# A change to a kernel

A Trainium2 kernel in raw Bass. Each change is traced through the code before it is run; then its result is given, and at the end why.

## The inputs

From the reference program:

~~~python
D_MODEL = 1024
BATCH = 1
SEQ = 256
DEPTH = 1
DEC_BATCH = 8
DEC_SEQ = 8
PAST_LEN = 2048
PAGE_SIZE = 128
D_MIX = D_MODEL
CONV_W = D_MIX // 2
CONV_GROUPS = 8
CONV_K = 3
LRU_W = D_MIX - CONV_W
LRU_HEADS = 8
LRU_HEAD_DIM = LRU_W // LRU_HEADS
LRU_CONV_K = 4
LRU_C = 8.0
N_EXPERTS = 32
TOP_K = 4
D_FF = D_MODEL
SWIGLU_LIMIT = 7.0
SWIGLU_ALPHA = 1.702
MOE_BLOCK = 128
LN_EPS = 1e-5
RMS_EPS = 1e-6
DEEPNORM_ALPHA = (2.0 * DEPTH) ** 0.25
DEEPNORM_BETA = (8.0 * DEPTH) ** -0.25
IN_COLS = 3 * CONV_W + 2 * LRU_W
kernel_name = "hybrid_conv_rglru_moe_decoder_step"
~~~

The reference program's inputs, by name, type and shape:

~~~text
x_prompt: float32 [1, 256, 1024]
x_sample: float32 [8, 8, 1024]
state_conv_a: float32 [1, 8, 2, 512]
state_conv_b: float32 [1, 8, 3, 512]
state_lru_h: float32 [1, 8, 512]
w_in: float32 [1, 1024, 2560]
conv_a_w: float32 [1, 3, 512]
conv_b_w: float32 [1, 4, 512]
conv_b_b: float32 [1, 512]
lru_wa: float32 [1, 8, 64, 64]
lru_ba: float32 [1, 512]
lru_wi: float32 [1, 8, 64, 64]
lru_bi: float32 [1, 512]
lru_lambda: float32 [1, 512]
gn_a: float32 [1, 512]
gn_b: float32 [1, 512]
w_out: float32 [1, 1024, 1024]
ln1_g: float32 [1, 1024]
ln1_b: float32 [1, 1024]
router_w: float32 [1, 1024, 32]
router_b: float32 [1, 32]
exp_w_gate: float32 [1, 32, 1024, 1024]
exp_b_gate: float32 [1, 32, 1024]
exp_w_up: float32 [1, 32, 1024, 1024]
exp_b_up: float32 [1, 32, 1024]
exp_w_down: float32 [1, 32, 1024, 1024]
exp_b_down: float32 [1, 32, 1024]
ln2_g: float32 [1, 1024]
ln2_b: float32 [1, 1024]
~~~

## The kernel

This version passes the check below. Parts that the changes do not touch are left out, as marked.

~~~python
import itertools
import math
from contextlib import ExitStack
import concourse.bass as bass
from concourse import mybir
P = 128
D = 1024
CH = D // P
SEQ = 256
NB, DS = 8, 8
T = SEQ + NB * DS
TILES = [(0, 128), (128, 128), (256, 64)]
# ... lines 13 to 19 left out
NE, TOPK = 32, 4
UT = 64
MAXU = NE + T * TOPK // UT
TABW = MAXU + 2
HALF = D // 2
SLOTW = 4 * D
# ... lines 26 to 28 left out
LN_EPS, RMS_EPS = 1e-5, 1e-6
# ... lines 30 to 43 left out
PRIOR = [0, 0, 0, 3, 2, 2]
FIRST_BANKS = (4, 5, 6, 7)
NORM_ORDER = (0, 2, 1)
GI = 4 + 128
BIAS_AFTER = 20
EARLY, LATE, LATER_BY = slice(2, 10), slice(10, 18), 8
# ... lines 50 to 52 left out
def hybrid_layer(nc, a):
# ... lines 54 to 56 left out
    with ExitStack() as ctx:
# ... lines 58 to 61 left out
        ring = sb("ring", [P, NSLOT, SLOTW])
        late_pad = sb("late_pad", [P, SLOTW])
        x = late_pad[:, 0:3 * D].rearrange("p (t n) -> p t n", n=D)
        ln_g = late_pad[:, 3 * D:4 * D]
# ... lines 66 to 78 left out
        gate_slot = sb("gate_slot", [P, 1])
        bias_parts = sb("bias_parts", [3 * NE, 2, D], bf16)
# ... lines 81 to 88 left out
        ln_b = sb("ln_b", [P, D])
        stats = sb("stats", [P, 3, 12])
        mean_var = sb("mean_var", [P, 3, 2])
        rstd = sb("rstd", [P, 3])
        shift = sb("shift", [P, 3])
# ... lines 94 to 96 left out
        AREA = 4 * SLOTW
        area = sb("area", [P, AREA])
        at = [0]
        def carve(parts, *dims):
            n = math.prod(dims)
            v = area[0:parts, at[0]:at[0] + n]
# ... lines 103 to 110 left out
        mult = carve(P, CT, OW)
        gate_c = carve(P, CT, T)
        gl = carve(P, CT, T)
        tmp = carve(P, CT, OW)
        conv_a = mult
        conv_gained = drive
        plain_a = decay
        params = carve(ROWS, CW)
        chan = carve(P, CT, CHAN)
        lam8 = carve(P, 2, CT)
        small = carve(P, 8, CT)
        wa_bd = carve(P, CT, P)
        wi_bd = carve(P, CT, P)
        sq_sum = carve(P, 2, T)
        mixT = sb("mixT", [P, CH, T])
        rms = sb("rms", [P, 6])[:, :]
# ... lines 127 to 134 stand in the diff
        gates_T = ln_b[:, HALF + HALF // 2:HALF + HALF // 2 + P + UT]
        down_bias = ln_b[:, 0:HALF]
        y_least = ln_b[:, HALF:HALF + HALF // 2].bitcast(bf16)
        area, AREA = unit_area, 4 * HALF
        at[0] = 0
        logit_part = carve(P, 3, P)
        replaced = carve(P, 3, NE + 8 - TOPK)
        top_v = carve(P, 3, 8)
        exps = carve(P, 3, NE)
        gsum = carve(P, 6)
        gained_w = carve(P, CH, NE)
        shifted_w = logit_part[:, 0:2, :].rearrange("p t (a e) -> p (t a) e", e=NE)
        const_part = carve(P, 2 * NE)
# ... lines 148 to 162 left out
        hTu, hid, sig, y_most = (unit_area[:, i * HALF:(i + 1) * HALF] for i in range(4))
        spread_last, y_last = y_most[:, 0:3 * GI - UT], sig
        y_parts = [y_most.bitcast(bf16)[:, 0:HALF], y_most.bitcast(bf16)[:, HALF:], y_least]
        rests = [unit_area[:, 0:D], unit_area[:, D:2 * D]]
        xT_flat = xT[:, :, :].rearrange("p c t -> p (c t)")
        mixT_flat = mixT[:, :, :].rearrange("p c t -> p (c t)")
        x_parts = [xT_flat[:, k * HALF:(k + 1) * HALF].bitcast(bf16) for k in range(5)] + \
            [mixT_flat[:, k * HALF:(k + 1) * HALF].bitcast(bf16) for k in range(3)]
        x_rows = mixT_flat[:, 3 * HALF:4 * HALF]
        xTu = mixT_flat[:, 4 * HALF:5 * HALF]
        states_out = mixT_flat[0:OUTS, 0:CW]
        bias_raw = mixT_flat[0:3 * NE, 0:2 * D].rearrange("p (m n) -> p m n", m=2)
# ... lines 175 to 177 left out
        bank = [ctx.enter_context(nc.psum_tensor(f"bank{i}", [P, 512], fp32)) for i in range(8)]
        S = {n: sem(n) for n in (
            "params_in gatew_in router_in ln1_in ln2_in "
            "ident_ok four_ok consts_ok pads_ok bd_zero hist_ok "
            "xt_psum xt_dve xt_act chan_psum chan_ok lam_dve lam_act lam_ok "
            "proj_done xl_ok gl_ok c_ok bank_dve plain_ok xc_ok gates_psum sig_ok gelu_in gelu_t ath_ok one_m mult_ok "
            "x_scaled h_ok sqb_ok rmsb_psum rmsb_in rmsb_ok yb_ok conv_ok gained_ok squared sqa_ok rmsa_psum rmsa_in rmsa_ok "
            "cv_ok states_ok states_psum states_sb states_dma "
            "lru_psum lru_left out_psum resid_ok chunks_used var_ok rstd_ok shift_ok norm_ok "
            "x1t_psum x1t_act part_psum part_ok logit_psum top_ok exp_ok chosen_ok rank_psum "
            "expert_col_ok expert_psum tab_ok bias_in bias_split gu_bias_used down_bias_in gates_T_psum gates_T_ok "
            "hi_ok rest_ok mid_ok low_zero parts_ok "
            "sel_ok "
# ... lines 191 to 197 stand in the diff
        arrived = [sem(f"arrived{c}") for c in range(CH)]
        piece_in = {3: {0: arrived[0], 3: arrived[1]}, 5: {0: arrived[2], 3: arrived[3]}}
        first_pieces_in = [arrived[4], arrived[5]]
        half_used = [sem(f"half_used{m}") for m in range(3)]
        product_done = ["gate_done", "up_done", "y_done"]
        block = ctx.enter_context(nc.Block())
        w_in_v = a["w_in"][0].rearrange("(c p) n -> p c n", p=P)
        w_out_v = a["w_out"][0].rearrange("(c p) n -> p c n", p=P)
        experts = [a["exp_w_gate"][0], a["exp_w_up"][0], a["exp_w_down"][0]]
        biases = [a["exp_b_gate"][0], a["exp_b_up"][0], a["exp_b_down"][0]]
        def slot_src(s, e):
            m = experts[s // 2]
            rows = m[e, (s % 2) * HALF:(s % 2 + 1) * HALF, :] if isinstance(e, int) else \
                m[bass.ds(e, 1), (s % 2) * HALF:(s % 2 + 1) * HALF, :].rearrange("o k n -> (o k) n")
            return rows.rearrange("(p c) n -> p (c n)", p=P)
        def pad_of(e, s):
            return pads[(NSLOT * (e - 1) + s - DIRECT) % len(pads)]
        def slot(s):
            return ring[:, s, :].rearrange("p (c n) -> p c n", n=D)
        def logits(t):
            return bank[LOGIT_BANKS[t]][:, 0:NE + 8 - TOPK]
        def sum_bank(t, h_):
            b = bank[SUM_BANKS[t][h_]]
            return b[:, :] if t < 2 else b[UT * h_:UT * h_ + UT, :]
# ... lines 222 to 225 left out
        def _(sp):
# ... lines 227 to 229 left out
            for i, (g, s) in enumerate(IN_GROUPS[:3]):
                group = ring[:, s, :].rearrange("p (c n) -> p c n", n=CW)
                if i == 0:
                    for c in range(CH):
                        sp.dma_start(group[:, c, :], w_in_v[:, c, g * CW:(g + 1) * CW])\
                            .then_inc(arrived[c] if c < CH - 1 else slot_loaded[s], 16)
# ... lines 236 to 238 left out
                sp.dma_start(group, w_in_v[:, :, g * CW:(g + 1) * CW]).then_inc(slot_loaded[s], 16)
# ... lines 240 to 248 left out
            for s in range(3):
                sp.dma_start(ring[:, s, :], slot_src(s, 0)).then_inc(slot_loaded[s], 16)
            sp.dma_start(router_w[:, :, :], a["router_w"][0].rearrange("(c p) e -> p c e", p=P))\
                .then_inc(S["router_in"], 16)
            sp.dma_start(router_b[:, :], a["router_b"].partition_broadcast(P).rearrange("p o n -> p (o n)"))\
                .then_inc(S["router_in"], 16)
            for v, name in ((ln_g, "ln1_g"), (ln_b, "ln1_b")):
                sp.dma_start(v[:, :], a[name].partition_broadcast(P).rearrange("p o n -> p (o n)"))\
                    .then_inc(S["ln1_in"], 16)
            for i, (g, s) in enumerate(IN_GROUPS[3:]):
                sp.wait_ge(S["proj_done"], CT * (i + 1))
                sp.dma_start(ring[:, s, :].rearrange("p (c n) -> p c n", n=CW),
                             w_in_v[:, :, g * CW:(g + 1) * CW]).then_inc(slot_loaded[s], 16)
            sp.wait_ge(S["proj_done"], 3 * CT)
            sp.dma_start(slot(5), w_out_v[:, CT:CH, :]).then_inc(slot_loaded[5], 16)
            sp.wait_ge(S["proj_done"], 4 * CT)
            sp.dma_start(slot(3), w_out_v[:, 0:CT, :]).then_inc(slot_loaded[3], 16)
            sp.wait_ge(S["proj_done"], 5 * CT)
            sp.dma_start(ring[:, 4, :], slot_src(4, 0)).then_inc(slot_loaded[4], 16)
# ... lines 268 to 273 left out
            for s, done, n in ((5, "lru_psum", 3), (3, "out_psum", 4)):
                sp.wait_ge(S[done], n)
                sp.dma_start(ring[:, s, :], slot_src(s, 0)).then_inc(slot_loaded[s], 16)
# ... lines 277 to 287 left out
            for g in range(4):
                h_ = g % 2
                sp.dma_start(down_bias[g * NE:(g + 1) * NE, :], a["exp_b_down"][0][:, h_ * HALF:(h_ + 1) * HALF])\
                    .then_inc(S["down_bias_in"], 16)
            def pad_load(s, e, dst, expert):
                if s < NSLOT - 1:
                    sp.wait_ge(slot_loaded[s + 1], e * 16 + 16 * PRIOR[s + 1])
                else:
                    sp.wait_ge(slot_loaded[0], e * 16 + 16)
                sp.sem_inc(S["sp_step"], 1)
# ... lines 298 to 302 left out
            for s, done in ((0, half_used[0]), (1, S["gate_done"])):
                pieces = [p for p in FIRST_PIECES if p[0] == s]
                for _, c, end in pieces:
                    i = FIRST_PIECES.index((s, c, end))
                    sp.wait_ge(S["chunks_used"], used * len(FIRST_PIECES) + i)
                    sp.sem_inc(S["sp_step"], 1)
                    sp.dma_start(ring[:, s, c * D:end * D], slot_src(s, 1)[:, c * D:end * D])\
                        .then_inc(first_pieces_in[s], 16)
                sp.wait_ge(done, used)
                sp.sem_inc(S["sp_step"], 1)
                sp.dma_start(ring[:, s, end * D:], slot_src(s, 1)[:, end * D:]).then_inc(first_pieces_in[s], 16)
            sp.wait_ge(first_pieces_in[0], 64)
            sp.sem_inc(slot_loaded[0], 16)
            sp.wait_ge(S["seeded"], 6)
            sp.wait_ge(S["parts_ok"], 3)
            sp.dma_start(pad_of(2, 0), slot_src(0, second)).then_inc(pad_loaded[0], 16)
            sp.wait_ge(first_pieces_in[1], 48)
            sp.sem_inc(slot_loaded[1], 16)
            for s in range(1, NSLOT):
                pad_load(s, 2, pad_of(2, s), second)
            with sp.Fori(3, LOOP_END, len(pads)) as e:
                for k in range(len(pads)):
                    expert = sp.value_load(expert_at[0:1, bass.ds(e + k, 1)], min_val=0, max_val=NE - 1)
                    for s in range(NSLOT):
                        pad_load(s, e + k, pad_of(3 + k, s), expert)
            for last in range(LOOP_END, NE - 2):
                for s in range(NSLOT):
# ... lines 330 to 335 stand in the diff
                sp.sem_inc(S["sp_step"], 1)
                if e < NE - 1 or s not in piece_in:
                    sp.dma_start(ring[:, s, :], slot_src(s, e)).then_inc(slot_loaded[s], 16)
                    continue
# ... lines 340 to 353 stand in the diff
                sp.sem_inc(slot_loaded[s], 16)
# ... lines 355 to 361 stand in the diff
                    sp.dma_start(dst, src).then_inc(S["out_dma"], 16)
            sp.wait_ge(S["out_dma"], 96)
            sp.wait_ge(S["states_dma"], 96)
        @block.gpsimd
        def _(pool):
            g = nc.gpsimd
            step = [0]
            def settle(ins):
                step[0] += 1
                ins.then_inc(S["pool_step"], 1)
                pool.wait_ge(S["pool_step"], step[0])
            settle(g.memset(ident[:, :], 0.0))
            g.affine_select(out=ident[:, :], in_=ident[:, :], compare_op=ALU.not_equal, fill=1.0, base=0,
# ... lines 375 to 396 left out
            samples = slice(S0, FW)
# ... lines 398 to 428 left out
            g.tensor_tensor(x[0:UT, 2, :], x[0:UT, 2, :], ln_b[0:UT, :], ALU.add).then_inc(x1_ok[2], 1)
            pool.wait_ge(x1_ok[2], 1)
            pool.wait_ge(S["norm_ok"], 2)
            settle(g.tensor_tensor(x[:, 1, 0:HALF], x[:, 1, 0:HALF], ln_g[:, 0:HALF], ALU.mult))
            g.tensor_tensor(x[:, 1, 0:HALF], x[:, 1, 0:HALF], ln_b[:, 0:HALF], ALU.add).then_inc(x1_ok[1], 1)
# ... lines 434 to 439 left out
            def move_pads(e, before, src, slots=range(NSLOT)):
                used = pool.value_load(units_through[0:1, before], min_val=1, max_val=MAXU)
                freed = (half_used[0], S["gate_done"], half_used[1], S["up_done"], half_used[2], S["y_done"])
                for s in slots:
                    pool.wait_ge(pad_loaded[s], (e - (s < DIRECT)) * 16)
                    pool.wait_ge(freed[s], used)
                    pool.sem_inc(S["pool_step"], 1)
                    if s > slots[0] or s == 0:
                        before_it = (s - 1) % NSLOT
                        pool.wait_ge(slot_loaded[before_it], (e - (s == 0)) * 16 + 16 * (PRIOR[before_it] + 1))
                        pool.sem_inc(S["pool_step"], 1)
                    for c in range(3):
                        g.tensor_copy(ring[:, s, c * D:(c + 1) * D], src(s)[:, c * D:(c + 1) * D])
                    g.tensor_copy(ring[:, s, 3 * D:], src(s)[:, 3 * D:]).then_inc(slot_loaded[s], 16)
            move_pads(1, slice(0, 1), lambda s: pad_of(1, s), range(DIRECT, NSLOT))
            move_pads(2, slice(1, 2), lambda s: pad_of(2, s))
            with pool.Fori(3, LOOP_END, len(pads)) as e:
                for k in range(len(pads)):
# ... lines 458 to 470 stand in the diff
            step = [0]
            def settle(ins):
                step[0] += 1
                ins.then_inc(S["act_step"], 1)
                act.wait_ge(S["act_step"], step[0])
            for row, name, n in ((ROW_WA, "conv_a_w", 3), (ROW_WB, "conv_b_w", 4)):
                act.dma_start(params[row:row + n, :], a[name][0]).then_inc(S["params_in"], 16)
            for row, name in ((ROW_CB, "conv_b_b"), (ROW_BA, "lru_ba"), (ROW_BI, "lru_bi"), (ROW_LAM, "lru_lambda"),
                              (ROW_GA, "gn_a"), (ROW_GB, "gn_b")):
                act.dma_start(params[row:row + 1, :], a[name]).then_inc(S["params_in"], 16)
            act.dma_start(params[ROW_SA:ROW_SB, :], a["state_conv_a"][0].rearrange("b k c -> (b k) c"))\
                .then_inc(S["params_in"], 16)
            act.dma_start(params[ROW_SB:ROW_H0, :], a["state_conv_b"][0].rearrange("b k c -> (b k) c"))\
# ... lines 484 to 497 left out
            s_.activation(small[:, 1, :], small[:, 0, :], ACT.Exp, scale=-1.0).then_inc(S["lam_act"], 1)
# ... lines 499 to 508 left out
            def gate_sigmoids(j):
                act.wait_ge(S["gates_psum"], j + 1)
                s_.activation(decay[:, j, :], bank[4][:, 0:OW], ACT.Sigmoid, bias=chan[:, j, ROW_BA:ROW_BA + 1])
                s_.activation(drive[:, j, :], bank[5][:, 0:OW], ACT.Sigmoid, bias=chan[:, j, ROW_BI:ROW_BI + 1])\
# ... lines 513 to 518 left out
            s_.activation(tmp[:, :, 0:T], tmp[:, :, 0:T], ACT.Tanh, scale=GELU_B).then_inc(S["gelu_t"], 1)
            act.wait_ge(S["lam_ok"], 1)
            act.wait_ge(S["sig_ok"], CT)
            for j in range(CT):
                settle(s_.activation(mult[:, j, :], decay[:, j, :], ACT.Tanh, scale=lam8[:, 1, j:j + 1]))
                s_.activation(decay[:, j, :], decay[:, j, :], ACT.Exp, scale=lam8[:, 0, j:j + 1])\
                    .then_inc(S["ath_ok"], 1)
            act.wait_ge(S["one_m"], 1)
            s_.activation(mult, mult, ACT.Sqrt).then_inc(S["mult_ok"], 1)
            act.wait_ge(S["xt_psum"], 3)
            for t, (t0, n) in enumerate(TILES):
                last = s_.mul(x[0:n, t, :], x[0:n, t, :], ALPHA)
            last.then_inc(S["x_scaled"], 1)
            act.wait_ge(S["sqb_ok"], 1)
            for j in range(CT):
                last = s_.mul(mixT[:, CT + j, :], mixT[:, CT + j, :], chan[:, j, ROW_GB:ROW_GB + 1])
            last.then_inc(S["yb_ok"], 1)
            for j in range(CT):
                act.wait_ge(S["conv_ok"], j + 1)
                s_.mul(conv_gained[:, j, :], conv_a[:, j, :], chan[:, j, ROW_GA:ROW_GA + 1])\
                    .then_inc(S["gained_ok"], 1)
            act.wait_ge(S["rmsb_in"], 1)
            s_.activation(rms[:, 0:2], rms[:, 0:2], ACT.Sqrt)
            s_.activation(rms[0:UT, 2:3], rms[0:UT, 2:3], ACT.Sqrt).then_inc(S["rmsb_ok"], 1)
# ... lines 543 to 545 left out
            s_.activation(rms[:, 3:5], rms[:, 3:5], ACT.Sqrt)
            s_.activation(rms[0:UT, 5:6], rms[0:UT, 5:6], ACT.Sqrt).then_inc(S["rmsa_ok"], 1)
# ... lines 548 to 559 left out
            def root(t):
                n = TILES[t][1]
                act.wait_ge(S["var_ok"], NORM_ORDER.index(t) + 1)
                s_.activation(rstd[0:n, t:t + 1], rstd[0:n, t:t + 1], ACT.Sqrt).then_inc(S["rstd_ok"], 1)
            def normed(t, cols):
                n = TILES[t][1]
                act.wait_ge(S["shift_ok"], NORM_ORDER.index(t) + 1)
                s_.activation(x[0:n, t, cols], x[0:n, t, cols], ACT.Identity, bias=shift[0:n, t:t + 1],
                              scale=rstd[0:n, t:t + 1]).then_inc(S["norm_ok"], 1)
# ... lines 569 to 574 left out
            normed(2, slice(0, D))
# ... lines 576 to 581 left out
            normed(1, slice(0, HALF))
            for i, t in enumerate(NORM_ORDER):
# ... lines 584 to 586 left out
                s_.activation(exps[:, t, :], logits(t)[:, 0:NE], ACT.Exp, bias=gsum[:, t:t + 1])\
# ... lines 588 to 607 left out
            for t in range(2):
                for h_ in range(2):
                    s_.mul(sum_bank(t, h_), x[:, t, h_ * HALF:(h_ + 1) * HALF], ALPHA).then_inc(S["seeded"], 1)
            act.wait_ge(S["gates_T_psum"], 1)
            for g in range(4):
                rows = slice(g * NE, (g + 1) * NE)
                t = g // 2
                if t == 0:
                    s_.copy(gates_T[rows, P:], bank[3][0:NE, 2 * P:T])
                last = s_.copy(gates_T[rows, 0:P], bank[3][0:NE, t * P:(t + 1) * P])
            last.then_inc(S["gates_T_ok"], 1)
            act.wait_ge(S["tab_ok"], 1)
            n_last = act.value_load(last_unit[0:1, 0:1], min_val=NE - 1, max_val=MAXU - 1)
            def unit(u, more_to_come):
                act.wait_ge(S["gate_free"], u + 1)
                s_.activation(sig, bank[0][:, :], ACT.Sigmoid, scale=SWISH).then_inc(S["sig_done"], 1)
                if more_to_come:
                    act.wait_ge(S["gathered"], u + 2)
                    s_.copy(x_rows, bank[3][:, :]).then_inc(S["rows_ok"], 1)
                act.wait_ge(S["hu_psum"], u + 1)
                s_.copy(hTu, bank[1][:, :]).then_inc(S["hu_ok"], 1)
                if more_to_come:
                    act.wait_ge(S["xu_psum"], u + 2)
                    s_.copy(xTu, bank[3][:, :]).then_inc(S["xu_ok"], 1)
                act.wait_ge(S["spread_psum"], u + 1)
                s_.copy(spread.rearrange("p t n -> p (t n)")[:, 0:3 * GI - UT] if more_to_come else spread_last,
                        bank[0][:, 0:3 * GI - UT]).then_inc(S["spread_ok"], 1)
# ... lines 635 to 641 stand in the diff
                s_.copy(y_parts[1], bank[1][:, :]).then_inc(S["y_mid_ok"], 1)
# ... lines 643 to 656 stand in the diff
        @block.vector
        def _(dve):
            v = nc.vector
            step = [0]
            def settle(ins):
                step[0] += 1
                ins.then_inc(S["dve_step"], 1)
                dve.wait_ge(S["dve_step"], step[0])
            v.memset(wa_bd, 0.0)
            v.memset(wi_bd, 0.0).then_inc(S["bd_zero"], 1)
            v.memset(xl_pad[:, :, 0:HIST], 0.0)
            v.memset(cv_pad[:, :, 0:HIST], 0.0)
            v.memset(cv_pad[:, :, S0:FW].rearrange("p c (b s) -> p c b s", s=SEG)[:, :, :, 0], 0.0)\
# ... lines 670 to 689 left out
            v.tensor_scalar(w, q, 1.0, None, ALU.add).then_inc(S["lam_dve"], 1)
            dve.wait_ge(S["lam_dve"], 2)
            settle(v.tensor_scalar(d, w, -1.0, None, ALU.add))
            settle(v.tensor_scalar(rec, d, 1e-30, None, ALU.max))
            settle(v.reciprocal(rec, rec))
# ... lines 695 to 699 left out
            settle(v.tensor_tensor(res, res, extra, ALU.add))
            settle(v.tensor_scalar(extra, lam, -1.0, 0.0, ALU.mult, ALU.max))
            settle(v.tensor_tensor(res, res, extra, ALU.add))
# ... lines 703 to 706 left out
            for j in range(CT):
                dve.wait_ge(S["xl_ok"], j + 1)
                settle(v.tensor_scalar(xc[:, j, :], xl_pad[:, j, 0:OW], chan[:, j, ROW_WB:ROW_WB + 1],
                                       chan[:, j, ROW_CB:ROW_CB + 1], ALU.mult, ALU.add))
                for k in range(1, 4):
                    last = v.scalar_tensor_tensor(xc[:, j, :], xl_pad[:, j, k:k + OW],
                                                  chan[:, j, ROW_WB + k:ROW_WB + k + 1], xc[:, j, :],
                                                  ALU.mult, ALU.add)
# ... lines 715 to 719 left out
            settle(v.tensor_tensor(bias_raw[0:2 * NE], bias_raw[0:2 * NE], bias_parts[0:2 * NE], ALU.subtract))
            settle(v.tensor_copy(bias_parts[0:2 * NE], bias_raw[0:2 * NE]))
            v.tensor_tensor(bias_parts[0:NE], bias_raw[0:NE], bias_parts[0:NE], ALU.subtract)\
# ... lines 723 to 727 left out
            settle(v.tensor_scalar(arg, arg, GELU_A, 1.0, ALU.mult, ALU.add))
            v.tensor_tensor(arg, arg, gl, ALU.mult).then_inc(S["gelu_in"], 1)
            dve.wait_ge(S["router_in"], 32)
            for dst, row in ((gained_w, ROW_LG), (shifted_w, ROW_LB)):
                for h_ in range(2):
                    part = slice(4 * h_, 4 * h_ + 4)
# ... lines 734 to 739 left out
            settle(v.scalar_tensor_tensor(gl, arg, 1.0, gl, ALU.add, ALU.mult))
# ... lines 741 to 750 left out
            v.scalar_tensor_tensor(mult, tmp, 1.0, mult, ALU.add, ALU.mult).then_inc(S["one_m"], 1)
# ... lines 752 to 762 left out
            v.tensor_tensor_scan(h, decay.rearrange("p c w -> p (c w)"), drive.rearrange("p c w -> p (c w)"),
                                 0.0, ALU.mult, ALU.add).then_inc(S["h_ok"], 1)
# ... lines 765 to 777 left out
            def conv_a_tile(j):
# ... lines 779 to 781 left out
                for k in range(1, 3):
                    last = v.scalar_tensor_tensor(conv_a[:, j, :], cv_pad[:, j, 1 + k:1 + k + OW],
                                                  chan[:, j, ROW_WA + k:ROW_WA + k + 1], conv_a[:, j, :],
                                                  ALU.mult, ALU.add)
# ... lines 786 to 801 left out
            def inv_rms_in(col, s):
                for n, c0, c1 in ((P, col, col + 2), (UT, col + 2, col + 3)):
                    last = v.tensor_scalar(rms[0:n, c0:c1], bank[7][0:n, c0:c1], 1.0 / CW, RMS_EPS, ALU.mult, ALU.add)
                settle(last)
                v.reciprocal(rms[:, col:col + 2], rms[:, col:col + 2])
                v.reciprocal(rms[0:UT, col + 2:col + 3], rms[0:UT, col + 2:col + 3]).then_inc(S[s], 1)
# ... lines 808 to 813 left out
            v.tensor_tensor(logit_offset, bank[7][:, CONST_COL + NE:CONST_COL + 2 * NE], router_b[:, :], ALU.add)
            dve.wait_ge(S["squared"], 1)
            v.reduce_sum(sq_sum[:, 1, :], sq.rearrange("p c t -> p t c"), AX.X).then_inc(S["sqa_ok"], 1)
            def add_product(t, banks, col, s):
                n = TILES[t][1]
                for h_ in range(2):
                    src = banks[h_][0:n, :] if t < 2 else banks[h_][UT * h_:UT * h_ + UT, :]
                    last = v.scalar_tensor_tensor(x[0:n, t, h_ * 512:(h_ + 1) * 512], src,
                                                  rms[0:n, col + t:col + t + 1],
                                                  x[0:n, t, h_ * 512:(h_ + 1) * 512], ALU.mult, ALU.add)
# ... lines 824 to 833 left out
            def moments(halves, t, n, s):
                v.bn_stats(stats[0:n, t, 0:6], halves[0])
                settle(v.bn_stats(stats[0:n, t, 6:12], halves[1]))
                inverse_variance(t, n, s)
            def inverse_variance(t, n, s):
                settle(v.bn_aggr(mean_var[0:n, t, :], stats[0:n, t, :].rearrange("p (a b) -> p a b", b=6)))
                settle(v.tensor_scalar(rstd[0:n, t:t + 1], mean_var[0:n, t, 1:2], LN_EPS, None, ALU.add))
                v.reciprocal(rstd[0:n, t:t + 1], rstd[0:n, t:t + 1]).then_inc(S[s], 1)
            def base_logits(t):
                n, i = TILES[t][1], NORM_ORDER.index(t)
                dve.wait_ge(S["rstd_ok"], i + 1)
                v.tensor_scalar(shift[0:n, t:t + 1], mean_var[0:n, t, 0:1], rstd[0:n, t:t + 1], -1.0,
                                ALU.mult, ALU.mult).then_inc(S["shift_ok"], 1)
                dve.wait_ge(S["shift_ok"], i + 1)
                settle(v.scalar_tensor_tensor(logit_base[0:n, t, :], bank[7][0:n, CONST_COL:CONST_COL + NE],
                                              shift[0:n, t:t + 1], logit_offset[0:n], ALU.mult, ALU.add))
            def affine(t, cols):
                settle(v.scalar_tensor_tensor(x[:, t, cols], x[:, t, cols], mean_var[:, t, 0:1], ln_g[:, cols],
                                              ALU.subtract, ALU.mult))
                v.scalar_tensor_tensor(x[:, t, cols], x[:, t, cols], rstd[:, t:t + 1], ln_b[:, cols],
                                       ALU.mult, ALU.add).then_inc(x1_ok[t], 1)
            dve.wait_ge(S["ln1_in"], 32)
            def residual(t):
# ... lines 857 to 861 left out
                moments([x[0:n, t, h_ * HALF:(h_ + 1) * HALF] for h_ in range(2)], t, n, "var_ok")
            def half_residual(t, h_, done):
                cols = slice(h_ * HALF, (h_ + 1) * HALF)
                dve.wait_ge(S["out_psum"], done)
                v.scalar_tensor_tensor(x[:, t, cols], bank[CONV_BANKS[t][h_]][:, :], rms[:, 3 + t:4 + t], x[:, t, cols],
                                       ALU.mult, ALU.add).then_inc(S["resid_ok"], 1)
                dve.wait_ge(S["resid_ok"], done)
                settle(v.bn_stats(stats[:, t, 6 * h_:6 * h_ + 6], x[:, t, cols]))
            def best_experts(t):
                n, i = TILES[t][1], NORM_ORDER.index(t)
                dve.wait_ge(S["logit_psum"], i + 1)
                settle(v.scalar_tensor_tensor(logits(t)[0:n, 0:NE], logits(t)[0:n, 0:NE], rstd[0:n, t:t + 1],
                                              logit_base[0:n, t, :], ALU.mult, ALU.add))
# ... lines 875 to 890 left out
            affine(0, slice(0, D))
            place_of_row = bank[0][:, 0:UT]
            dve.wait_ge(S["x1t_act"], 3)
            v.tensor_scalar(place_of_row, iota_s[:, :], 1.0, None, ALU.add)
            half_residual(1, 1, 4)
            inverse_variance(1, P, "var_ok")
            def first_members(t, rank_at):
                settle(v.scalar_tensor_tensor(first_place[:, t:t + 1], rank_at, 1.0, chosen[:, t, 0:1], ALU.add, ALU.mult))
# ... lines 899 to 911 left out
            affine(1, slice(HALF, D))
            def members(where, u):
                for t in range(3):
                    last = v.tensor_scalar(member[:, t, :], iota_s[:, :], unit_base[:, u], where(t),
                                           ALU.add, ALU.is_equal)
# ... lines 917 to 926 left out
            settle(v.tensor_tensor_scan(ends[:, 1:NE + 1], more_at, ones[:, 0:NE], 0.0, ALU.add, ALU.add))
# ... lines 928 to 932 left out
            v.tensor_scalar(last_unit[:, :], ends[0:1, NE:NE + 1], -1.0, None, ALU.add)
            settle(v.tensor_tensor(moved, ends[:, LATE], ends[:, EARLY], ALU.subtract))
            settle(v.tensor_tensor(moved, moved, swapped, ALU.mult))
            v.scalar_tensor_tensor(expert_at[:, EARLY], swapped[0:1], float(LATER_BY), iota_e[0:1, EARLY],
                                   ALU.mult, ALU.add)
            v.scalar_tensor_tensor(expert_at[:, LATE], swapped[0:1], float(-LATER_BY), iota_e[0:1, LATE],
                                   ALU.mult, ALU.add)
            v.tensor_tensor(start_of[:, EARLY], ends[:, EARLY], moved, ALU.add)
            settle(v.tensor_tensor(start_of[:, LATE], ends[:, LATE], moved, ALU.subtract))
            settle(v.scalar_tensor_tensor(pos, start_of.unsqueeze(1).to_broadcast([P, 3, NE]), float(UT),
                                          rank, ALU.mult, ALU.add))
            settle(v.scalar_tensor_tensor(place, pos, 1.0, chosen[:, :, :], ALU.add, ALU.mult))
# ... lines 945 to 955 left out
            settle(v.reciprocal(gsum[:, 3:6], gsum[:, 3:6]))
# ... lines 957 to 959 left out
            settle(v.tensor_tensor(gate_rest, gate_of, gate_parts[:, :, :, 0], ALU.subtract))
            settle(v.tensor_copy(gate_parts[:, :, :, 1], gate_rest))
            settle(v.tensor_tensor(gate_parts[:, :, :, 2], gate_rest, gate_parts[:, :, :, 1], ALU.subtract))
            dve.wait_ge(S["member_ok"], 3)
            gated_members(first_member, slice(0, 1))
# ... lines 965 to 967 left out
            for t in range(2):
                dve.wait_ge(S["hi_ok"], t + 1)
                v.tensor_tensor(rests[t], x[:, t, :], x_parts[3 * t], ALU.subtract).then_inc(S["rest_ok"], 1)
            dve.wait_ge(S["rest_ok"], 2)
            dve.wait_ge(S["mid_ok"], 1)
            v.tensor_tensor(x_parts[2], rests[0], x_parts[1], ALU.subtract).then_inc(S["parts_ok"], 1)
            dve.wait_ge(S["parts_ok"], 1)
            dve.wait_ge(S["hi_ok"], 3)
            v.tensor_tensor(rests[0][0:UT], x[0:UT, 2, :], x_parts[6][0:UT, :], ALU.subtract)\
# ... lines 977 to 979 left out
            v.tensor_tensor(x_parts[5], rests[1], x_parts[4], ALU.subtract).then_inc(S["parts_ok"], 1)
            dve.wait_ge(S["rest_ok"], 3)
            dve.wait_ge(S["mid_ok"], 4)
            v.tensor_tensor(x_parts[7][0:UT, :], rests[0][0:UT], x_parts[7][0:UT, :], ALU.subtract)\
                .then_inc(S["parts_ok"], 1)
            dve.wait_ge(S["banks_open"], 1)
            for h_ in range(2):
                v.tensor_scalar(sum_bank(2, h_), x[0:UT, 2, h_ * HALF:(h_ + 1) * HALF], ALPHA, None, ALU.mult)\
                    .then_inc(S["seeded"], 1)
            n_last = dve.value_load(last_unit[0:1, 0:1], min_val=NE - 1, max_val=MAXU - 1)
            def unit(u, then=None):
# ... lines 991 to 1003 left out
                v.scalar_tensor_tensor(hid, bank[1][:, :], 1.0, hid, ALU.add, ALU.mult).then_inc(S["hid_ok"], 1)
                dve.wait_ge(S["spread_ok"], u + 1)
                if not then:
# ... lines 1007 to 1009 left out
                    v.reduce_sum(gate_slot[:, :], gate_part[:, :], AX.X).then_inc(S["gate_slot_ok"], 1)
                else:
                    v.reduce_sum(gate_slot[:, :], spread[:, :, 0:4], AX.XY).then_inc(S["gate_slot_ok"], 1)
                    dve.wait_ge(S["gu_bias_used"], u + 1)
                    v.tensor_copy(bias_sel[:, :], four_ident[0:3 * NE, next_expert].to_broadcast([3 * NE, UT]))\
                        .then_inc(S["sel_ok"], 1)
                    dve.wait_ge(S["member_ok"], u + 4)
                    gated_members(member, next_expert)
                    dve.wait_ge(S["y_hi_ok"], u + 1)
                    v.scalar_tensor_tensor(bank[1][:, :], bank[1][:, :], gate_slot[:, 0:1], y_parts[0],
                                           ALU.mult, ALU.subtract).then_inc(S["y_rest_ok"], 1)
                    dve.wait_ge(S["y_mid_ok"], u + 1)
                    v.tensor_tensor(y_parts[2], bank[1][:, :], y_parts[1], ALU.subtract).then_inc(S["y_ok"], 1)
            with dve.Fori(0, n_last) as u:
                at_place = dve.value_load(unit_expert[0:1, bass.ds(u + 1, 1)], min_val=0, max_val=NE - 1)
# ... lines 1025 to 1039 stand in the diff
            settle(v.bn_stats(stats[:, 2, 0:6], pair[:, :]))
            settle(v.tensor_copy(stats[0:UT, 2, 6:12], stats[UT:P, 2, 0:6]))
            settle(v.bn_aggr(mean_var[0:UT, 2, :], stats[0:UT, 2, :].rearrange("p (a b) -> p a b", b=6)))
            settle(v.tensor_scalar(rstd[0:UT, 2:3], mean_var[0:UT, 2, 1:2], LN_EPS, None, ALU.add))
            v.reciprocal(rstd[0:UT, 2:3], rstd[0:UT, 2:3]).then_inc(S["ln2_var"], 1)
# ... lines 1045 to 1050 stand in the diff
        @block.tensor
        def _(pe):
            mm = nc.tensor.matmul
            def early_warm(n):
                for _ in range(n):
                    mm(bank[6][:, 0:P], ident[:, :], ident[:, :], start=True, stop=True)
            pe.wait_ge(S["ident_ok"], 1)
            early_warm(5)
            for t, (t0, n) in enumerate(TILES):
                pe.wait_ge(x_in[t], 16)
                for c in range(CH):
                    b, col = 2 * t + c // 4, (c % 4) * n
                    last = nc.tensor.transpose(bank[b][:, col:col + n], x[0:n, t, c * P:(c + 1) * P],
                                               ident[0:n, 0:n])
# ... lines 1065 to 1091 left out
            for c in range(CH):
                pe.wait_ge(arrived[c] if c < CH - 1 else slot_loaded[first_slot], 16)
# ... lines 1094 to 1101 left out
            for gi, (g, s) in enumerate(IN_GROUPS):
# ... lines 1103 to 1106 left out
                for j in range(CT):
                    if j == 0:
                        pe.wait_ge(slot_loaded[s], 16 * seen[s])
# ... lines 1110 to 1137 left out
            pe.wait_ge(slot_loaded[5], 32)
# ... lines 1139 to 1146 left out
            pe.wait_ge(slot_loaded[3], 48)
# ... lines 1148 to 1210 left out
            def first_gather(t):
                n = TILES[t][1]
                pe.wait_ge(x1_ok[t], X1_SHARES[t])
                for side in range(2):
                    last = mm(bank[7][side * UT:(side + 1) * UT, :], first_member[0:n, t, :],
                              x[0:n, t, side * HALF:(side + 1) * HALF], start=t == 0, stop=t == 1,
                              skip_group_check=True)
                return last
            one, every = slice(0, 1), slice(0, NE)
# ... lines 1220 to 1246 left out
            def gather():
                for k in range(8):
                    for side in range(2):
                        last = mm(bank[3][side * UT:(side + 1) * UT, :], member[:, k // 3, :],
                                  x_parts[k][:, side * HALF:(side + 1) * HALF], start=k == 0, stop=k == 7,
# ... lines 1252 to 1258 left out
            def open_bank(b):
                return mm(bank[b][:, :], ones_bf[0:3 * NE, :], bias_parts[:, 0, 0:HALF], start=True, stop=True)
# ... lines 1261 to 1280 left out
            def product(b, m, left, s, e, between=None, pieces=False):
                for hf in range(2):
                    by_piece = pieces and 2 * m + hf in piece_in
                    if not by_piece:
                        pe.wait_ge(slot_loaded[2 * m + hf], e * 16 + 16 * (PRIOR[2 * m + hf] + 1))
                    w = slot(2 * m + hf)
                    for c in range(4):
# ... lines 1288 to 1291 left out
                        for side in range(2):
                            last = mm(bank[b][side * UT:(side + 1) * UT, :], lhsT,
                                      w[:, c, side * HALF:(side + 1) * HALF],
# ... lines 1295 to 1302 left out
            def biased(b, m):
                for side in range(2):
                    last = mm(bank[b][side * UT:(side + 1) * UT, :], bias_sel[:, :],
                              bias_parts[:, m, side * HALF:(side + 1) * HALF], start=True, stop=False, skip_group_check=True)
                return last
            def gated_biases():
                pe.wait_ge(S["down_bias_in"], 64)
                for g, t, h_ in ((0, 0, 0), (1, 0, 1), (2, 1, 0), (3, 1, 1), (0, 2, 0), (1, 2, 1)):
                    rows = slice(g * NE, (g + 1) * NE)
                    cols = slice(0, P) if t < 2 else slice(P, P + UT)
                    mm(sum_bank(t, h_), gates_T[rows, cols], down_bias[rows, :],
                       start=False, stop=False, skip_group_check=True)
            def combine(u):
                pe.wait_ge(S["spread_ok"], u + 1)
                pe.wait_ge(S["y_ok"], u + 1)
                for t, (t0, n) in enumerate(TILES):
                    for k in range(3):
                        for h_ in range(2):
                            rows = slice(UT * h_, UT * h_ + UT)
# ... lines 1322 to 1329 stand in the diff
                        last = mm(sum_bank(t, h_), spread_last[rows, t * GI + 4:t * GI + 4 + n], y_last[rows, :],
                                  start=False, stop=True, skip_group_check=True)
                    last.then_inc(S["combined"], 1)
            def unit(u, e, results=None, more_to_come=True):
                pe.wait_ge(S["sel_ok"], u + 1)
                biased(0, 0)
                pe.wait_ge(S["xu_ok"], u + 1)
                product(0, 0, xTu, "gate_done", e, between=results)
                biased(1, 1).then_inc(S["gu_bias_used"], 1)
                product(1, 1, xTu, "up_done", e, pieces=not more_to_come)
                if more_to_come:
                    pe.wait_ge(S["gates_T_ok"], 1)
                    pe.wait_ge(S["parts_ok"], 3)
# ... lines 1343 to 1358 left out
            def later_units(first, end):
                with pe.Fori(first, end) as before:
                    e = pe.value_load(unit_expert[0:1, bass.ds(before + 1, 1)], min_val=0, max_val=NE - 1)
                    pe.wait_ge(S["spread_ok"], before + 1)
                    unit(before + 1, e, lambda: combine(before))
            unit(0, 0, gates_transposed)
            n_last = pe.value_load(last_unit[0:1, 0:1], min_val=NE - 1, max_val=MAXU - 1)
# ... lines 1366 to 1368 left out
            later_units(BIAS_AFTER, n_last - 1)
            e = pe.value_load(unit_expert[0:1, bass.ds(n_last, 1)], min_val=0, max_val=NE - 1)
            pe.wait_ge(S["spread_ok"], n_last)
            unit(n_last, e, lambda: combine(n_last - 1), more_to_come=False)
            last_combine()
_INS = ["x_prompt", "x_sample", "state_conv_a", "state_conv_b", "state_lru_h", "w_in", "conv_a_w", "conv_b_w",
        "conv_b_b", "lru_wa", "lru_ba", "lru_wi", "lru_bi", "lru_lambda", "gn_a", "gn_b", "w_out", "ln1_g", "ln1_b",
        "router_w", "router_b", "exp_w_gate", "exp_b_gate", "exp_w_up", "exp_b_up", "exp_w_down", "exp_b_down",
        "ln2_g", "ln2_b"]
_OUTS = [("y_prompt", (1, SEQ, D)), ("y_sample", (NB, DS, D)), ("prompt_conv_a", (1, 1, 2, CW)),
# ... lines 1379 to 1395 left out
~~~

## The check

Each version is built for the chip and then run in the instruction-level simulator with its race detector on. The run must end, and the outputs must be finite and agree with the reference within bounds. A version can fail by a data race, a semaphore race, a deadlock, NaN or inf, wrong values, a read of memory that it has not written, or a refusal by the build. The simulator fills memory that was never written with NaN and refuses most reads of bytes that still belong to an earlier tile. The race detector takes semaphore waits and drains, with what follows from them, as order. Queue order serves between TensorE's matmuls and transposes, except in the row-tile case below; on another engine it does not order a compute instruction's write after an earlier compute instruction's read, whatever the distance. It also counts as data races, when nothing orders them, two engines on one PSUM bank and 32-partition quadrant, reads included; two matmuls from different row tiles of one tiling mode into one bank and quadrant; and two Pool instructions in which different Q7 cores both read or both write the same 16 partitions, the cores being counted from each operand's start partition. A wait on an engine's compute instruction covers its earlier compute instructions. Most reads of SBUF or PSUM bytes last written under another tensor's name are refused, padding included.

## Change 1, to the kernel above

~~~diff
--- before.py
+++ after.py
@@ -127,8 +127,10 @@
         states = sb("states", [P, CT, 64])[:, :, :]
         pads = [area[:, i * SLOTW:(i + 1) * SLOTW] for i in range(4)] + [late_pad[:, :]]
         result = area[:, 0:3 * D].rearrange("p (t n) -> p t n", n=D)
-        ln2_g, ln2_b = (area[:, SLOTW + i * D:SLOTW + (i + 1) * D] for i in range(2))
-        pair_g, pair_b = (area[:, SLOTW + 2 * D + i * HALF:SLOTW + 2 * D + (i + 1) * HALF] for i in range(2))
+        ln2_both = area[:, SLOTW:SLOTW + 2 * D]
+        pair_both = area[:, SLOTW + 2 * D:SLOTW + 3 * D].rearrange("p (m n) -> p m n", m=2)
+        ln2_g, ln2_b = (ln2_both[:, i * D:(i + 1) * D] for i in range(2))
+        pair_g, pair_b = (pair_both[:, i, :] for i in range(2))
         unit_area = sb("unit_area", [P, 4 * HALF])
         place = sb("place", [P, 3, NE])[:, :, :]
         gate_of = sb("gate_of", [P, 3, NE])[:, :, :]
@@ -191,7 +193,7 @@
             "gate_done gate_free up_done up_free sig_done glu_ok hid_ok banks_open "
             "member_ok gathered rows_ok xu_psum xu_ok hu_psum hu_ok y_done y_ok "
             "gate_slot_ok y_hi_ok y_rest_ok y_mid_ok gate_ident_ok gated_ok spread_psum spread_ok seeded combined "
-            "ln2_centred ln2_var ln2_rstd ln2_scaled out_dma dve_step act_step pool_step sp_step").split()}
+            "ln2_wide ln2_centred ln2_var ln2_rstd ln2_scaled last_y_ok out_dma dve_step act_step pool_step sp_step").split()}
         slot_loaded = [sem(f"slot_loaded{i}") for i in range(NSLOT)]
         pad_loaded = [sem(f"pad_loaded{i}") for i in range(NSLOT)]
         x_in, x1_ok, ln2_ok = ([sem(f"{n}{t}") for t in range(3)] for n in ("x_in", "x1_ok", "ln2_ok"))
@@ -330,6 +332,10 @@
                     pad_load(s, last, pad_of(last, s), last)
             freed = (half_used[0], S["gate_done"], half_used[1], S["up_done"], half_used[2], S["y_done"])
             for e, s in itertools.product((NE - 2, NE - 1), range(NSLOT)):
+                if s == 0 and e == NE - 1:
+                    for v, name in ((ln2_g, "ln2_g"), (ln2_b, "ln2_b")):
+                        sp.dma_start(v[0:NE, :], a[name].partition_broadcast(NE).rearrange("p o n -> p (o n)"))\
+                            .then_inc(S["ln2_in"], 16)
                 if s == 0:
                     used = sp.value_load(units_through[0:1, e - 1:e], min_val=1, max_val=MAXU)
                 sp.wait_ge(freed[s], used)
@@ -340,14 +346,6 @@
                 for c, end in ((0, 3), (3, 4)):
                     sp.dma_start(ring[:, s, c * D:end * D], slot_src(s, NE - 1)[:, c * D:end * D])\
                         .then_inc(piece_in[s][c], 16)
-            sp.wait_ge(slot_loaded[4], 16 * (NE - 1 + PRIOR[4]))
-            for v, name in ((ln2_g, "ln2_g"), (ln2_b, "ln2_b")):
-                sp.dma_start(v[:, :], a[name].partition_broadcast(P).rearrange("p o n -> p (o n)"))\
-                    .then_inc(S["ln2_in"], 16)
-            for v, name in ((pair_g, "ln2_g"), (pair_b, "ln2_b")):
-                for h_ in range(2):
-                    sp.dma_start(v[UT * h_:UT * h_ + UT, :], a[name][:, h_ * HALF:(h_ + 1) * HALF]
-                                 .partition_broadcast(UT).rearrange("p o n -> p (o n)")).then_inc(S["ln2_in"], 16)
             for s in piece_in:
                 for piece in piece_in[s].values():
                     sp.wait_ge(piece, 32)
@@ -355,7 +353,10 @@
             for t, (t0, n) in enumerate(TILES):
                 for h_ in range(2):
                     cols = slice(h_ * HALF, (h_ + 1) * HALF)
-                    sp.wait_ge(ln2_ok[t], h_ + 1 if t < 2 else 1)
+                    if t == 1 and h_ == 1:
+                        sp.wait_ge(S["ln2_centred"], 3)
+                    else:
+                        sp.wait_ge(ln2_ok[t], h_ + 1 if t == 0 else 1)
                     dst = a["y_prompt"][0, t0:t0 + n, cols] if t < 2 else \
                         a["y_sample"].rearrange("b s d -> (b s) d")[:, cols]
                     src = result[:, t, cols] if t < 2 else result[UT * h_:UT * h_ + UT, 2, 0:HALF]
@@ -458,13 +459,25 @@
                     move_pads(e + k, bass.ds(e + (k - 1), 1), lambda s, k=k: pad_of(3 + k, s))
             for last in range(LOOP_END, NE - 2):
                 move_pads(last, slice(last - 1, last), lambda s, last=last: pad_of(last, s))
-            pool.wait_ge(S["ln2_in"], 96)
-            for t in range(2):
-                for h_ in range(2):
-                    cols = slice(h_ * HALF, (h_ + 1) * HALF)
-                    pool.wait_ge(S["ln2_scaled"], 2 * t + h_ + 1)
-                    g.tensor_tensor(result[:, t, cols], result[:, t, cols], ln2_b[:, cols], ALU.add)\
-                        .then_inc(ln2_ok[t], 1)
+            pool.wait_ge(S["ln2_in"], 32)
+            g.tensor_copy(ln2_both[NE:2 * NE, :], ln2_both[0:NE, :]).then_inc(S["ln2_wide"], 1)
+            pool.wait_ge(S["ln2_wide"], 1)
+            g.tensor_copy(ln2_both[UT:P, :], ln2_both[0:UT, :]).then_inc(S["ln2_wide"], 1)
+            pool.wait_ge(S["ln2_wide"], 2)
+            for h_ in range(2):
+                rows = slice(UT * h_, UT * h_ + UT)
+                g.tensor_copy(pair_both[rows, :, :], ln2_both[rows, :].rearrange("p (m n) -> p m n", m=2)
+                              [:, :, h_ * HALF:(h_ + 1) * HALF]).then_inc(S["ln2_wide"], 1)
+            for h_ in range(2):
+                cols = slice(h_ * HALF, (h_ + 1) * HALF)
+                pool.wait_ge(S["ln2_scaled"], h_ + 1)
+                g.tensor_tensor(result[:, 0, cols], result[:, 0, cols], ln2_g[:, cols], ALU.mult)                    .then_inc(S["ln2_wide"], 1)
+                pool.wait_ge(S["ln2_wide"], 5 + h_)
+                g.tensor_tensor(result[:, 0, cols], result[:, 0, cols], ln2_b[:, cols], ALU.add)\
+                    .then_inc(ln2_ok[0], 1)
+            pool.wait_ge(S["ln2_scaled"], 3)
+            g.tensor_tensor(result[:, 1, 0:HALF], result[:, 1, 0:HALF], ln2_b[:, 0:HALF], ALU.add)\
+                .then_inc(ln2_ok[1], 1)
         @block.scalar
         def _(act):
             s_ = nc.scalar
@@ -635,7 +648,7 @@
                 act.wait_ge(S["y_done"], u + 1)
                 act.wait_ge(S["gate_slot_ok"], u + 1)
                 if not more_to_come:
-                    s_.mul(y_last, bank[1][:, :], gate_slot[:, 0:1]).then_inc(S["y_ok"], 1)
+                    s_.mul(y_last, bank[1][:, :], gate_slot[:, 0:1]).then_inc(S["last_y_ok"], 1)
                     return
                 s_.mul(y_parts[0], bank[1][:, :], gate_slot[:, 0:1]).then_inc(S["y_hi_ok"], 1)
                 act.wait_ge(S["y_rest_ok"], u + 1)
@@ -643,14 +656,20 @@
             with act.Fori(0, n_last) as u:
                 unit(u, True)
             unit(n_last, False)
-            for t in range(2):
-                act.wait_ge(S["ln2_var"], t + 1)
-                s_.activation(rstd[:, t:t + 1], rstd[:, t:t + 1], ACT.Sqrt).then_inc(S["ln2_rstd"], 1)
-                act.wait_ge(S["ln2_rstd"], t + 1)
-                for h_ in range(2):
-                    cols = slice(h_ * HALF, (h_ + 1) * HALF)
-                    act.wait_ge(S["ln2_centred"], 2 * t + h_ + 1)
-                    s_.mul(result[:, t, cols], result[:, t, cols], rstd[:, t:t + 1]).then_inc(S["ln2_scaled"], 1)
+            act.wait_ge(S["ln2_var"], 1)
+            s_.activation(rstd[:, 0:1], rstd[:, 0:1], ACT.Sqrt).then_inc(S["ln2_rstd"], 1)
+            act.wait_ge(S["ln2_rstd"], 1)
+            settle(s_.mul(shift[:, 0:1], shift[:, 0:1], rstd[:, 0:1]))
+            for h_ in range(2):
+                s_.activation(result[:, 0, h_ * HALF:(h_ + 1) * HALF], sum_bank(0, h_), ACT.Identity,
+                              bias=shift[:, 0:1], scale=rstd[:, 0:1]).then_inc(S["ln2_scaled"], 1)
+            act.wait_ge(S["ln2_var"], 2)
+            s_.activation(rstd[:, 1:2], rstd[:, 1:2], ACT.Sqrt).then_inc(S["ln2_rstd"], 1)
+            act.wait_ge(S["ln2_rstd"], 2)
+            for h_ in range(2):
+                cols = slice(h_ * HALF, (h_ + 1) * HALF)
+                act.wait_ge(S["ln2_centred"], h_ + 1)
+                s_.mul(result[:, 1, cols], result[:, 1, cols], rstd[:, 1:2]).then_inc(S["ln2_scaled"], 1)
             act.wait_ge(S["ln2_var"], 3)
             for rows in (slice(UT, P), slice(0, UT)):
                 s_.activation(rstd[rows, 2:3], rstd[0:UT, 2:3], ACT.Sqrt).then_inc(S["ln2_rstd"], 1)
@@ -1025,15 +1044,21 @@
                 e = dve.value_load(expert_at[0:1, bass.ds(at_place, 1)], min_val=0, max_val=NE - 1)
                 unit(u, (bass.ds(e, 1), bass.ds(u + 1, 1)))
             unit(n_last)
-            dve.wait_ge(S["ln2_in"], 96)
-            for t in range(2):
-                halves = [sum_bank(t, h_) for h_ in range(2)]
-                dve.wait_ge(S["combined"], t + 1)
-                moments(halves, t, P, "ln2_var")
-                for h_ in range(2):
-                    cols = slice(h_ * HALF, (h_ + 1) * HALF)
-                    v.scalar_tensor_tensor(result[:, t, cols], halves[h_], mean_var[:, t, 0:1], ln2_g[:, cols],
-                                           ALU.subtract, ALU.mult).then_inc(S["ln2_centred"], 1)
+            dve.wait_ge(S["ln2_wide"], 4)
+            dve.wait_ge(S["combined"], 1)
+            v.bn_stats(stats[:, 0, 0:6], sum_bank(0, 0))
+            settle(v.bn_stats(stats[:, 0, 6:12], sum_bank(0, 1)))
+            settle(v.bn_aggr(mean_var[:, 0, :], stats[:, 0, :].rearrange("p (a b) -> p a b", b=6)))
+            settle(v.tensor_scalar(rstd[:, 0:1], mean_var[:, 0, 1:2], LN_EPS, None, ALU.add))
+            v.tensor_scalar(shift[:, 0:1], mean_var[:, 0, 0:1], -1.0, None, ALU.mult)
+            v.reciprocal(rstd[:, 0:1], rstd[:, 0:1]).then_inc(S["ln2_var"], 1)
+            dve.wait_ge(S["combined"], 2)
+            halves = [sum_bank(1, h_) for h_ in range(2)]
+            moments(halves, 1, P, "ln2_var")
+            for h_ in range(2):
+                cols = slice(h_ * HALF, (h_ + 1) * HALF)
+                v.scalar_tensor_tensor(result[:, 1, cols], halves[h_], mean_var[:, 1, 0:1], ln2_g[:, cols],
+                                       ALU.subtract, ALU.mult).then_inc(S["ln2_centred"], 1)
             pair = bank[SUM_BANKS[2][0]]
             pair_result = result[:, 2, 0:HALF]
             dve.wait_ge(S["combined"], 3)
@@ -1045,6 +1070,8 @@
             settle(v.tensor_copy(mean_var[UT:P, 2, 0:1], mean_var[0:UT, 2, 0:1]))
             settle(v.scalar_tensor_tensor(pair_result, pair[:, :], mean_var[:, 2, 0:1], pair_g,
                                           ALU.subtract, ALU.mult))
+            dve.wait_ge(S["ln2_scaled"], 4)
+            v.tensor_tensor(result[:, 1, HALF:D], result[:, 1, HALF:D], ln2_b[:, HALF:D], ALU.add)                .then_inc(S["ln2_centred"], 1)
             dve.wait_ge(S["ln2_rstd"], 4)
             v.scalar_tensor_tensor(pair_result, pair_result, rstd[:, 2:3], pair_b, ALU.mult, ALU.add)\
                 .then_inc(ln2_ok[2], 1)
@@ -1322,8 +1349,7 @@
                             mm(sum_bank(t, h_), spread[rows, t, 4:4 + n], y_parts[k][rows, :],
                                start=False, stop=False, skip_group_check=True)
             def last_combine():
-                pe.wait_ge(S["spread_ok"], n_last + 1)
-                pe.wait_ge(S["y_ok"], n_last + 1)
+                pe.wait_ge(S["last_y_ok"], 1)
                 for t, (t0, n) in enumerate(TILES):
                     for h_ in range(2):
                         rows = slice(UT * h_, UT * h_ + UT)
~~~

### Trace

**Step 1. The hunks.**
1. `ln2_both` (`area` columns SLOTW to SLOTW+2D) and `pair_both` (the next D columns, as [P, 2, 512]) replace four separate views.
2. Semaphores `ln2_wide` and `last_y_ok` are added.
3. SP: two 32-partition loads into `ln2_g`, `ln2_b` before `(NE-1, 0)`.
4. SP: six loads and a wait on `slot_loaded[4]` are removed.
5. SP: the output wait for tile 1, half 1 becomes `ln2_centred >= 3`.
6. Pool: four widening copies, then multiply and add on tile 0 and one add on tile 1.
7. Act: the last `y_ok` becomes `last_y_ok`.
8. Act: tile 0 is normalised straight from PSUM with `shift` and `rstd`.
9. DVE: tile 0 has statistics only; tile 1 is centred.
10. DVE: an added add on `result[:, 1, HALF:D]`.
11. PE: `last_combine` waits only `last_y_ok >= 1`.

**Step 2. Views.** `pair_both` covers SLOTW+2D to SLOTW+3D, and m=2 gives n=512. `pair_g` is the first half and `pair_b` the second, the same columns as before. The views are taken before `area, AREA = unit_area, 4 * HALF`, so they lie in the old `area`, inside `pads[1]`. They keep that tensor's name.

**Step 3. Can the early load hit a pad still being read?** The loads precede `(NE-1, 0)` = (31, 0). SP has by then passed (30, 5): `sp.wait_ge(freed[s], used)`, with `freed[5]` = `y_done` and `used` = `units_through[29]`. So the y product of expert 29's last unit is done. That product waits for `slot_loaded[5]`, which for 29 comes from the last `g.tensor_copy(...).then_inc(slot_loaded[s], 16)` of `move_pads(29, …)`, the last of `range(LOOP_END, NE - 2)`. That is the last Pool instruction reading any pad, and Pool took the pad loads through `pad_loaded`. All pad traffic is therefore ordered before the load. The removed `slot_loaded[4]` wait protected nothing more.

**Step 4. Counts on `ln2_in`.** Two DMAs of 16 make 32, and Pool waits 32, the full sum, so both landed. The old waits for 96 are both gone (Pool and DVE). No printed wait still asks for more.

**Step 5. Widening copies, bytes.** Copy 1 reads rows 0–31 (loaded) and writes 32–63. After `ln2_wide >= 1`, copy 2 reads 0–63 and writes 64–127. After `>= 2`, pair copy h=0 reads rows 0–63, columns [m, 0:512] of the [64, 2, 1024] view; h=1 reads rows 64–127, columns [m, 512:1024]. Both shapes are [64, 2, 512] on each side. That matches the old layout: lower rows hold the first half, upper rows the second. All operands are SBUF, starting at partitions 0, 32 or 64. No byte is read unwritten.

**Step 6. Do different Q7 cores meet on the same partitions without order?** Counted from the start partition, copy 1 writes 32–63 with cores 0 and 1, while the preceding pad copies write those rows with cores 2 and 3. The Trainium skill's GPSIMD page says consecutive Pool instructions are no barrier between cores. The wait on `ln2_in` closes this: the DMA was issued after `y_done`, which follows that copy's `slot_loaded[5]`. Copy 2 and the pair copies each sit behind a `ln2_wide` wait. The two pair copies, unordered with each other, touch disjoint rows 0–63 and 64–127.

Next is the full 128-row multiply, where cores 4–7 take rows 64–127, against pair copy h=1, where cores 0–3 did. Pool waits `ln2_scaled >= 1`. That comes from Act after `ln2_var >= 1`, from DVE after `dve.wait_ge(S["ln2_wide"], 4)`, which includes pair copy h=1. Ordered.

**Step 7. `ln2_wide` arithmetic.** Copies give 1, 2, 3, 4; multiply h=0 gives 5 and is awaited with `5 + h_` = 5; multiply h=1 gives 6, awaited at 6. Only Pool increments. The multiply of half 1 and the add of half 0 use different columns and the same cores.

**Step 8. Tile 0 on DVE and Act.** After `combined >= 1`, DVE takes both `bn_stats`; the second is settled, covering the first. `bn_aggr` and the epsilon add are settled. Then `shift` = −mean, then the reciprocal carries `ln2_var`, and waiting on it covers `shift`. Act does Sqrt, waits `ln2_rstd >= 1`, settles `shift * rstd`, then computes Identity(rstd·y − mean·rstd). That is the right formula; Pool multiplies by gain and adds bias. `shift` was last used in the first norm, long ordered by later semaphores. Its bytes are rewritten whole in column 0 for 128 rows.

Is there a PSUM conflict while Act reads `sum_bank(0, h_)`? DVE's reads of those banks precede `ln2_var`, and PE's writes precede `combined` 1. DVE meanwhile reads tile 1's banks, and PE writes those of tiles 1 and 2. The definition of `SUM_BANKS` is left out; the existing overlap of live accumulations needs tile 0's and tile 1's full-bank sums to be distinct.

**Step 9. Same-engine writes after reads.** Act reads `rstd[:, 0:1]` in the Identity instructions and then writes `rstd[:, 1:2]`: another column. DVE's tile 1 moments write `stats`, `mean_var` and `rstd` at index 1 only. `shift`'s read of `mean_var[:, 0, 0:1]` has no later writer printed. Clean.

**Step 10. Tile 1.** DVE centres two halves (`ln2_centred` 1, 2); Act waits each and scales (`ln2_scaled` 3, 4). Pool waits 3 and adds on columns 0–511. DVE waits 4 and adds on 512–1023, with `ln2_centred` reaching 3; SP sends that half only then. Half 0 is sent at `ln2_ok[1] >= 1`, tile 0 at `ln2_ok[0]` 1 and 2. Only DVE increments `ln2_centred`, so value 3 has one meaning. Act's waits of 1 and 2 are unaffected.

**Step 11. Deadlock?** DVE's wait for `ln2_scaled` 4 comes after its third `ln2_var`, and Act's scaling needs only `ln2_var` 2 and `ln2_centred` 2, both already issued. `ln2_rstd` still reaches 4: 1, 2, and two pair roots. DVE's early wait for `ln2_wide` 4 depends on SP and Pool, which wait on products of expert 29, finished without this tail. No cycle.

**Step 12. `last_y_ok`.** `combine(u)` runs to u = n_last − 1 and asks `y_ok` at most n_last, which DVE supplies. `last_combine` lost its `spread_ok` wait, yet `spread_last` is written by Act earlier on its queue than `s_.mul(y_last, …)`, so waiting on that multiply covers it. `y_last` and `spread_last` are both covered. PE parts in lines 1343–1358 are left out; nothing printed asks `y_ok` for n_last + 1.

**Step 13. Weighing.** No fault was found. The riskiest new access is the 128-row Pool multiply after the offset pair copy, closed by `dve.wait_ge(S["ln2_wide"], 4)` through `ln2_var` and `ln2_scaled`. Next comes the early load over `pads[1]`, closed by the `freed[5]` wait of expert 30. The forecast is a pass, with leftover doubt on the unprinted lines.

Verdict before the run: it passes the check (chance of passing: 85 in 100).

### Result

The version passed the check. It also gave the right result on a Trainium2 chip.

## Why change 1 passed

A near version failed with a semaphore race:

~~~text
SemaphoreRace: SP (I-545) waits for semaphore $242 ln2_ok1 >= 1, which can be met by Pool (I-1273) (incremented it to 1) and also by DVE (I-2080) (incremented it to 2): on hardware the wait may pass after either.
~~~

From that version to this one:

~~~diff
--- before.py
+++ after.py
@@ -354,5 +354,8 @@
                 for h_ in range(2):
                     cols = slice(h_ * HALF, (h_ + 1) * HALF)
-                    sp.wait_ge(ln2_ok[t], h_ + 1 if t < 2 else 1)
+                    if t == 1 and h_ == 1:
+                        sp.wait_ge(S["ln2_centred"], 3)
+                    else:
+                        sp.wait_ge(ln2_ok[t], h_ + 1 if t == 0 else 1)
                     dst = a["y_prompt"][0, t0:t0 + n, cols] if t < 2 else \
                         a["y_sample"].rearrange("b s d -> (b s) d")[:, cols]
@@ -1069,5 +1072,5 @@
                                           ALU.subtract, ALU.mult))
             dve.wait_ge(S["ln2_scaled"], 4)
-            v.tensor_tensor(result[:, 1, HALF:D], result[:, 1, HALF:D], ln2_b[:, HALF:D], ALU.add).then_inc(ln2_ok[1], 1)
+            v.tensor_tensor(result[:, 1, HALF:D], result[:, 1, HALF:D], ln2_b[:, HALF:D], ALU.add)                .then_inc(S["ln2_centred"], 1)
             dve.wait_ge(S["ln2_rstd"], 4)
             v.scalar_tensor_tensor(pair_result, pair_result, rstd[:, 2:3], pair_b, ALU.mult, ALU.add)\
~~~

The weakest place is the pair of stores for tile 1, because its two halves are now finished by different engines. Pool adds `ln2_b` to columns 0 to 511 after `ln2_scaled >= 3` and increments `ln2_ok[1]`. DVE adds it to columns 512 to 1023 after `ln2_scaled >= 4`. Nothing printed orders the two adds against each other.

In the near version the DVE add also ended in `.then_inc(ln2_ok[1], 1)`. The message names SP's wait for `ln2_ok1 >= 1`, which Pool (I-1273) or DVE (I-2080) can meet. If DVE came first, SP could send half 0 before Pool's add. That outcome on a chip was not run.

Here the DVE add ends in `.then_inc(S["ln2_centred"], 1)`, and SP's store of half 1 follows `sp.wait_ge(S["ln2_centred"], 3)`. Only DVE increments that semaphore: 1 and 2 while centring, 3 with this add. `ln2_ok[1]` is left with Pool's single increment, so `>= 1` means half 0 is done.

The deciding rule comes from the message: a wait that stands for one engine's work must not be able to pass on another engine's unordered increment. In the kernel before the change Pool alone incremented `ln2_ok[t]` for tiles 0 and 1, twice and in order, so the same wait was sound.

The trace in hindsight. The forecast was right. Step 10 decided it: it counts `ln2_centred` to 3, notes that "Only DVE increments `ln2_centred`", and gives half 0 of tile 1 to `ln2_ok[1] >= 1`. It does not say that Pool is now the sole incrementer of `ln2_ok[1]`, which is the point the near version broke, though its account of the adds shows it. Step 8 rested on the unprinted `SUM_BANKS`, and step 12 left PE lines that are not printed open; the pass settles both for the checker, and the chip run gave the right result.

To carry over. When work that one engine finished under a counting semaphore is split between two engines, check that no wait on that semaphore can now pass on either engine's increment, and recount any semaphore that takes over the moved signal.
